# Convolution, FFN, differential attention and mixture-of-experts trunk over 256 tokens

A Trainium2 kernel in Tile, and a series of changes to it. Each change is traced through the code, then its result is given.

The kernel carries two 128-token tiles in `xs` through a convolution mixer, a dense FFN, differential attention and a routed mixture of experts. Attention weights land by DMA in rooms of `rawp`, are split into high and low parts in rooms of `split`, and enter PSUM by the three matmuls of `mm3`. Inside `tc.manual_schedule(engines={PE, ACT, DVE})` those engines follow the code, and `ATTENTION` and `ROUTE` give each event a position between matmuls, sixteen per weight block. Expert weights are prefetched by `fetch` into a ring of 22 rooms whose pools are named by `ORDER`. Each expert gathers up to 96 slots in groups of 32, `wide`, `down` and, for the last chunk of the last expert, `down_last` multiply them, and tracked accesses to tiles order engines against each other.

## The inputs

The reference program's inputs, by name, type and shape:

~~~text
x: float32 [1, 256, 1024]
ln_mix: float32 [2, 1024]
ln_ffn: float32 [2, 1024]
conv_w_in: float32 [1, 1024, 3072]
conv_w: float32 [1, 3, 1024]
conv_w_out: float32 [1, 1024, 1024]
ln_kv: float32 [1024]
w_kv: float32 [1024, 2048]
k_norm: float32 [64]
attn_w_q: float32 [1, 1024, 1024]
q_norm: float32 [1, 64]
lam_params: float32 [1, 4, 64]
sub_norm: float32 [1, 128]
attn_w_o: float32 [1, 1024, 1024]
ffn_w_gu: float32 [1, 1024, 5632]
ffn_w_down: float32 [1, 2816, 1024]
router_w: float32 [1, 1024, 8]
moe_w_gu: float32 [1, 8, 1024, 7168]
moe_w_down: float32 [1, 8, 3584, 1024]
~~~

## The kernel

This version passes the check below. Parts that the changes do not touch are left out, as marked.

~~~python
import math
from contextlib import ExitStack
from functools import partial
import concourse.bass as bass
import concourse.tile as tile
from concourse import mybir
from concourse._compat import with_exitstack
from concourse.masks import make_identity
F32 = mybir.dt.float32
F32R = mybir.dt.float32r
I32 = mybir.dt.int32
AF = mybir.ActivationFunctionType
ALU = mybir.AluOpType
AX = mybir.AxisListType
PSUM = bass.MemoryType.PSUM
P = 128
EPS = 1e-6
NEG = -1e30
CUTS = [(0, 512), (512, 512)]
SPLIT, RAW, ROOMS, PAIRS = 4, 5, 7, 5
ORDER = "YYYBBXXXBBXXBYYSSSSXHH"
WARM, N_WARM = 14, (0, 1, 1)
GROUP, GROUPS, AT_ONCE = 32, 3, 2
AT_FIRST = 6
SLOTS = GROUP * GROUPS
TURNS = [0, 5, 1, 2, 6, 3, 4, 7]
LIGHT = 5
CONV = [6, 7, 10, 13]
ATTENTION = [
    0, 4, 7, 15, 9, 19.01, 21.01, 27.01, 26, 28, 27, 32.01, 32, 34, 39, 41, 42, 50, 53.5, 65, 46.01, 48.01, 53, 57,
    66.3, 74, 77.5, 40, 49.5, 52, 70, 56, 63.01, 56.01, 64, 66.02, 72.01, 71, 75.02, 75.04, 76.5, 79, 84, 78.3,
    81.02, 86, 89.5, 91.5, 89, 98, 72, 81.01, 88.5, 100, 77, 83, 82.01, 93, 92, 98.01, 96.01, 103, 102.5, 105.01,
    105, 118, 10, 10.01, 11, 17.01, 17, 19, 20, 21, 27.02, 31, 27.03, 31.02, 31.01, 33, 37, 37.01, 41.01, 41.02, 44,
    44.01, 46, 46.005, 48, 48.005, 58, 58.01, 60, 60.01, 62, 62.01, 64.01, 64.02, 75, 75.01, 76, 76.001, 78, 78.01,
    80, 80.01, 90, 90.01, 94, 94.01, 94.02, 94.03, 95, 96, 105.02, 111, 111.01, 111.03, 111.02, 111.04, 114, 114.01]
ROUTE = [
    121, 124, 122, 124.01, 122.01, 125, 124.02, 125.01, 124.03, 128.0, 125.03, 128.05, 127, 128.06, 128.02, 128.1,
    128.11, 125.02, 128.01, 128.03, 128.3, 128.31, 128.12, 128.13, 128.17, 128.18, 128.32, 128.33, 128.04, 128.19,
    128.08, 128.09, 128.14, 128.15, 128.22, 128.24, 128.26, 128.28, 128.23, 128.25, 128.27, 128.29, 121.01, 128.16,
    128.21, 128.07, 128.2]
@with_exitstack
def trunk(ctx: ExitStack, tc: tile.TileContext, x, ln_mix, ln_ffn, conv_w_in, conv_w, conv_w_out,
          ln_kv, w_kv, k_norm, attn_w_q, q_norm, lam_params, sub_norm, attn_w_o, ffn_w_gu,
          ffn_w_down, router_w, moe_w_gu, moe_w_down, out):
    nc = tc.nc
    D = x.shape[2]
    KD = D // P
    NT = x.shape[1] // P
    NE = moe_w_gu.shape[1]
    FE = moe_w_down.shape[2]
    F = ffn_w_down.shape[1]
    PE, ACT, DVE = mybir.EngineType.PE, mybir.EngineType.Activation, mybir.EngineType.DVE
    LAM_INIT = 0.8 - 0.6 * math.exp(-0.3)
    assert NT == 2 and KD == 8
    const = ctx.enter_context(tc.tile_pool(name="const", bufs=1))
    small = ctx.enter_context(tc.tile_pool(name="small", bufs=4))
    psum = ctx.enter_context(tc.tile_pool(name="psum", bufs=4, space=PSUM))
    split = ctx.enter_context(tc.tile_pool(name="split", bufs=SPLIT))
    rawp = ctx.enter_context(tc.tile_pool(name="raw", bufs=RAW))
    hTp = ctx.enter_context(tc.tile_pool(name="hT", bufs=3))
    pairs = ctx.enter_context(tc.tile_pool(name="pairs", bufs=PAIRS))
    rooms = ctx.enter_context(tc.tile_pool(name="rooms", bufs=ROOMS))
    n_ = [0]
    def nm(s):
        n_[0] += 1
        return f"{s}_{n_[0]}"
    def room(*dims, dt=F32, pool=rooms):
        t = pool.tile([P, 2048], F32, tag="raw", name=nm("room"))
        t = t.bitcast(dt) if dt is not F32 else t
        names = "abc"[:len(dims)]
        spec = f"p ({' '.join(names)}) -> p {' '.join(names)}"
        return t[:, :math.prod(dims)].rearrange(spec, **dict(zip(names, dims)))
    def bank(tag="B"):
        return psum.tile([P, 512], F32, tag=tag, name=nm("ps" + tag))
    def bank3(tag="B"):
        return bank(tag).rearrange("p (a b) -> p a b", b=P)
    def col_src(w, c0, n):
        return w.rearrange("(k p) n -> p k n", p=P)[:, :, c0:c0 + n]
    def row_src(w, r0, n):
        return w[r0:r0 + n].rearrange("(k p) n -> p k n", p=P)
    def load(src, pieces=1, pool=None):
        if not isinstance(src, tuple):
            m = src.shape[1] // 2
            src = (src[:, :m], src[:, m:])
        got = []
        for part in src:
            a, b = part.shape[1:]
            v = room(a, b, pool=pool() if pool else rawp)
            s = a // pieces
            for i in range(pieces):
                nc.sync.dma_start(v[:, i * s:(i + 1) * s], part[:, i * s:(i + 1) * s])
            got += [v[:, i] for i in range(a)]
        return got
    def in_split():
        r = room(2, 1024, dt=F32R, pool=split)
        return r[:, 0], r[:, 1]
    def in_room():
        r = room(2, 1024, dt=F32R, pool=pairs)
        return r[:, 0], r[:, 1]
    places = [[in_room] * 4, [in_split] * 4]
    def quarter(v, g, place):
# ... lines 102 to 105 left out
        def to_hi(j=None):
            if j is None and g is None:
                nc.scalar.activation(hi[:, :n * b], whole, AF.Copy)
            else:
                for j in range(n) if j is None else [j]:
                    nc.scalar.activation(got[j][0], v[j], AF.Copy, scale=1.0 if g is None else g[:, j:j + 1])
# ... lines 112 to 121 left out
        return got, to_hi, to_lo
    def quarters(v, g=None):
        places.append(places.pop(0))
        per = max(1, 1024 // v[0].shape[1])
        return [quarter(v[i:i + per], None if g is None else g[:, i:i + per], place)
                for i, place in zip(range(0, len(v), per), places[0])]
# ... lines 128 to 135 left out
    def mm3(ps, xh, xl, wh, wl, first, last):
        nc.tensor.matmul(ps, xh, wh, start=first, stop=False)
        nc.tensor.matmul(ps, xl, wh, start=False, stop=False)
        nc.tensor.matmul(ps, xh, wl, start=False, stop=last)
    def run_at(at, i):
        for p, f in at:
            if p == i:
                f()
    def cols(ps, xT, w, outer="k", at=()):
        n = len(w)
        w0 = w[0][0].shape[1]
        ts_ = range(len(ps))
        order = [(t, k) for k in range(n) for t in ts_] if outer == "k" else [(t, k) for t in ts_ for k in range(n)]
        for i, (t, k) in enumerate(order):
            run_at(at, i)
            xh, xl = xT(t)
            mm3(ps[t][:, :w0], xh[:, k], xl[:, k], *w[k], k == 0, k == n - 1)
    def rows(acc, aT, w, first, last, outer="all", f0=0, at=(), cuts=CUTS):
        n = len(w)
        ts_, hs_ = range(len(acc)), range(len(cuts))
        if outer == "all":
            seq = [(t, h, k) for k in range(n) for t in ts_ for h in hs_]
        else:
            hs = [(h, k) for h in hs_ for k in range(n)]
            ks = [(h, k) for k in range(n) for h in hs_]
            seq = [(t, h, k) for t in ts_ for h, k in (ks if outer[t] == "k" else hs)]
        for i, (t, h, k) in enumerate(seq):
            run_at(at, i)
            c, m = cuts[h]
            s = slice(c, c + m)
            wh, wl = (i[:, s] for i in w[k])
            mm3(acc[t][h][:, :m], aT[t][0][:, f0 + k], aT[t][1][:, f0 + k], wh, wl,
                first and k == 0, last and k == n - 1)
    xs = [const.tile([P, D], F32, tag=f"x{t}", name=f"x{t}") for t in range(NT)]
    def load_x(t):
        nc.sync.dma_start(xs[t], x[0, t * P:(t + 1) * P, :])
    def rows_of(src):
        return src.rearrange("j (k p) -> (j k) p", p=P)
    misc = room(2, 1024)
# ... lines 175 to 188 left out
    wr = const.tile([P, KD, NE], F32, tag="wr", name="wr")
    nc.sync.dma_start(wr, router_w[0].rearrange("(k p) e -> p k e", p=P))
    ident = const.tile([P, P], F32, tag="ident", name="ident")
    make_identity(nc, ident)
    mhalf = const.tile([P, 16], F32, tag="mhalf", name="mhalf")
    nc.vector.memset(mhalf, -0.5)
    def turned(rows_, name):
        n = rows_.shape[0]
        got = const.tile([P, n], F32, tag=name, name=name)
        pw = bank()
        nc.tensor.transpose(pw[:, :n], rows_, ident[:n, :n])
        nc.vector.tensor_copy(got, pw[:, :n])
        return got
# ... lines 202 to 204 left out
    neg_lam = const.tile([P, 1], F32, tag="nlam", name="neg_lam")
    def late_consts():
# ... lines 207 to 210 left out
        ls = small.tile([P, 2], F32, tag="ls", name="ls", bufs=1)
        nc.vector.tensor_reduce(ls, lpm, axis=AX.X, op=ALU.add)
        le = small.tile([P, 2], F32, tag="le", name="le", bufs=1)
# ... lines 214 to 217 left out
    def rstd_of(ss, n, scale, pre=None):
        r = small.tile([P, 16], F32, tag="rstd", name=nm("rstd"), bufs=6)[:, :n]
# ... lines 220 to 227 left out
    def evac(hi, lo, ps):
        nc.scalar.activation(hi, ps, AF.Copy)
        nc.vector.tensor_sub(lo, ps, hi.bitcast(F32))
    def evac_by(hi, lo, ps, g):
        nc.scalar.activation(hi, ps, AF.Copy, scale=g)
        nc.vector.scalar_tensor_tensor(lo, ps, g, hi.bitcast(F32), op0=ALU.mult, op1=ALU.subtract)
    def rms(xt):
        ss = small.tile([P, 1], F32, tag="ss", name=nm("ss"))
        nc.scalar.activation(misc[:, 1], xt, AF.Square, accum_out=ss)
        return rstd_of(ss, 1, 1.0 / D)
    def new_T():
        t = room(2, KD, P, dt=F32R, pool=hTp)
        return t[:, 0], t[:, 1]
    def untransposed(t):
        return t.rearrange("p k n -> p (k n)")
    def residual(acc, t, h):
        s = slice(h * 512, h * 512 + 512)
        nc.vector.tensor_add(xs[t][:, s], acc[t][h], xs[t][:, s])
    def accs(n=NT):
        return [[bank("A") for _ in range(2)] for _ in range(n)]
    class Norm:
        def __init__(self):
            self.hT, self.r = {}, {}
        def half(self, t, b, acc=None):
            if acc:
                residual(acc, t, b)
# ... lines 254 to 260 left out
        def of(self, t):
            return self.hT[t]
        def turn(self, t, b, acc=None):
            def run():
                with tc.high_priority():
                    self.half(t, b, acc)
            return run
        def rms(self, t):
            def run():
                self.r[t] = rms(xs[t])
            return run
    w = conv_w_in[0]
    N = Norm()
# ... lines 274 to 282 left out
    bc_, uz_ = room(2, NT, 512), room(2, NT, 512)
    def in_tile(c0, at=(), v=None):
        ps = [bank("A") for _ in range(NT)]
        cols(ps, N.of, halves(load(col_src(w, c0, 512)) if v is None else v, g_mix0), "t", at)
        return ps
    def to_T(src, dst):
        pt = bank3()
        for k in range(4):
            nc.tensor.transpose(pt[:, k], src[:, k * P:(k + 1) * P], ident)
        nc.scalar.activation(dst, pt, AF.Copy)
    def to_bT(h, t, b):
        return lambda: to_T(b[t], bT[:, 4 * h:4 * h + 4, t * P:(t + 1) * P])
# ... lines 295 to 308 left out
    def scaled(ps, i):
        got = [bc_[:, i, t] for t in range(NT)]
        for t in range(NT):
            nc.scalar.activation(got[t], ps[t], AF.Copy, scale=N.r[t])
        return got
# ... lines 314 to 333 left out
    N = Norm()
# ... lines 335 to 370 left out
        def turn_act(n=n, act=act, aT=aT, gi=gi):
            for t in range(NT):
                aT.append(glu_T(act[t], n, aT_[gi % 2][:, t, 0], aT_[gi % 2][:, t, 1]))
# ... lines 374 to 382 left out
    N = N2
    places[:] = [[in_split] * 4]
    local = ctx.enter_context(tc.tile_pool(name="local", bufs=2, reuse_waits="tile"))
# ... lines 386 to 393 left out
    mask = local.tile([P, 512], F32, tag="ah", name="mask", bufs=1)[:, :2 * P]
# ... lines 395 to 397 left out
    class Normed:
        def __init__(self, ps, groups, width, pre):
# ... lines 400 to 403 left out
            ss = small.tile([P, 8], F32, tag="gss", name=nm("gss"))[:, :groups]
            nc.vector.tensor_reduce(ss, sq.rearrange("p (g w) -> p g w", w=width), axis=AX.X, op=ALU.add)
            self.r = rstd_of(ss, groups, 1.0 / width, pre)
        def scale(self):
            g, w = self.groups, self.width
            self.kn = local.tile([P, 512], F32, tag="act", name=nm("kn"), bufs=3)
            nc.vector.tensor_tensor(self.kn.rearrange("p (g w) -> p g w", w=w),
                                    self.ps.rearrange("p (g w) -> p g w", w=w),
                                    self.r[:, :, None].to_broadcast([P, g, w]), op=ALU.mult)
        def turn(self, g, hi, lo):
            pt = bank3()
            for k in range(4):
                nc.tensor.transpose(pt[:, k], self.kn[:, k * P:(k + 1) * P], ident)
            evac_by(hi, lo, pt, g)
    class Heads:
        def __init__(self, ps, g, room):
            self.ps, self.g, self.n = ps, g, {}
            self.h, self.l = room[:, 0], room[:, 1]
        def norm(self, t):
            def run():
                self.n[t] = Normed(self.ps[t], 8, 64, N.r[t].to_broadcast([P, 8]))
            return run
        def scale(self, t):
            return lambda: self.n[t].scale()
        def turn(self, t):
            s = slice(t * P, (t + 1) * P)
            return lambda: self.n[t].turn(self.g, self.h[:, :, s], self.l[:, :, s])
    def value(ps, t, room):
        return lambda: evac_by(room[:, 2 * t], room[:, 2 * t + 1], ps[t], N.r[t])
    class Softmax:
        def __init__(self, q, k, t):
            self.q, self.k, self.t, self.nk = q, k, t, (t + 1) * P
            self.mx = small.tile([P, 8], F32, tag="mx", name=nm("mx"))
            self.sm = {}
        def scores(self, h0, n):
            q, k, nk = self.q, self.k, self.nk
            qs = slice(self.t * P, (self.t + 1) * P)
            def run():
                ps = [bank(), bank()]
                for h in range(h0, h0 + n):
                    for c in range(2):
                        d = slice(c * 64, c * 64 + 64)
                        mm3(ps[c][:, (h - h0) * nk:(h - h0 + 1) * nk], q.h[d, h, qs], q.l[d, h, qs],
                            k.h[d, h, :nk], k.l[d, h, :nk], True, True)
                for h in range(h0, h0 + n):
                    for c in range(2):
                        s = weights[self.t][:, h, c]
                        nc.vector.tensor_tensor_reduce(
                            out=s, in0=ps[c][:, (h - h0) * nk:(h - h0 + 1) * nk], in1=mask[:, 2 * P - nk:],
                            scale=1.0, scalar=-3.0e38, op0=ALU.add, op1=ALU.max,
                            accum_out=self.mx[:, 2 * h + c:2 * h + c + 1])
                        self.sm[h, c] = s
            return run
        def join(self):
            nmx = small.tile([P, 8], F32, tag="nmx", name=nm("nmx"))
            nc.vector.tensor_scalar(nmx, self.mx, -1.0, None, op0=ALU.mult)
            se = small.tile([P, 8], F32, tag="se", name=nm("se"))
            for h in range(4):
                for c in range(2):
                    j = 2 * h + c
                    s = self.sm[h, c]
                    nc.scalar.activation(s, s, AF.Exp, bias=nmx[:, j:j + 1], accum_out=se[:, j:j + 1])
            self.se = se
        def joined(self):
            se = self.se
            self.r = small.tile([P, 4], F32, tag=f"r{self.t}", name=nm("r"), bufs=2)
            nc.vector.reciprocal(self.r, se[:, 0::2])
            c = small.tile([P, 4], F32, tag="c", name=nm("c"))
            nc.vector.reciprocal(c, se[:, 1::2])
            nc.vector.scalar_tensor_tensor(c, c, neg_lam, se[:, 0::2], op0=ALU.mult, op1=ALU.mult)
            self.c = c
        def combine(self):
            c = self.c
            p0, p1 = (weights[self.t][:, :, i] for i in range(2))
            for h in range(4):
                nc.scalar.activation(self.sm[h, 1], self.sm[h, 1], AF.Copy, scale=c[:, h:h + 1])
            nc.gpsimd.tensor_tensor(p0, p0, p1, op=ALU.add)
        def turn(self):
            n = self.t + 1
            self.ph, self.pl = probs[self.t][:, 0], probs[self.t][:, 1]
            for b in range(n):
                pt = bank3()
                for j in range(4):
                    h, kb = divmod(4 * b + j, n)
                    nc.tensor.transpose(pt[:, j], self.sm[h, 0][:, kb * P:(kb + 1) * P], ident)
                evac(self.ph[:, 4 * b:4 * b + 4], self.pl[:, 4 * b:4 * b + 4], pt)
    mixed = {}
    def mix(sm, v, i):
        def run():
            n = sm.t + 1
            po = bank()
            for h in range(4):
                s = slice(h * P, (h + 1) * P)
                for kb in range(n):
                    vh, vl = v[:, 2 * kb], v[:, 2 * kb + 1]
                    mm3(po[:, s], sm.ph[:, h * n + kb], sm.pl[:, h * n + kb], vh[:, s], vl[:, s],
                        kb == 0, kb == n - 1)
            mixed[i, sm.t] = Normed(po, 4, P, sm.r)
        return run
    def out_s(i, t):
        return lambda: mixed[i, t].scale()
    def out_T(i, t):
        return lambda: mixed[i, t].turn(g_o, oT[t][0][:, 4 * i:4 * i + 4], oT[t][1][:, 4 * i:4 * i + 4])
    chunks = [(f, min(2048, FE - f)) for f in range(0, FE, 2048)]
    ring, ahead = [0], []
    ring_ = []
    def new_room():
        if len(ring_) < len(ORDER):
            i = ORDER[len(ring_)]
            ring_.append(last_x if len(ring_) == ORDER.rindex("X") else room(2048, pool={"X": rooms, "Y": pairs, "B": rawp, "S": split, "H": hTp}[i]))
        ring[0] += 1
        return ring_[(ring[0] - 1) % len(ORDER)]
    def by_rows(t):
        return t.rearrange("p (i n) -> p i n", i=2)
    def gate_up_rooms(w, f, n, up):
        src = w.rearrange("(k p) (two n) -> two k p n", p=P, two=2)[up][:, :, f:f + n]
        return [[(slice(0, n), src[k])] for k in range(KD)]
    def down_rooms(w, f, n, apart=False):
        src = w[f:f + n].rearrange("(r p i) n -> r p i n", p=P, i=2)
        if apart:
            return [[(slice(i * D, i * D + D), src[r][:, i]) for i in range(2)] for r in range(n // 256)]
        return [[(None, src[r])] for r in range(n // 256)]
    def load_room(parts):
        r = new_room()
        for c, src in parts:
            nc.sync.dma_start(by_rows(r) if c is None else r[:, c], src)
        return r
    def in_order(experts_, fast=False):
# ... lines 532 to 547 left out
    def weights_of(e):
        if e == 0:
            return moe_w_gu[0, 0], moe_w_down[0, 0]
        return tuple(w[0, bass.ds(numbers[e], 1)].rearrange("o d n -> (o d) n") for w in (moe_w_gu, moe_w_down))
    def all_rooms():
        return in_order((weights_of(e) for e in range(NE)), True)
    srcs = all_rooms()
    def fetch(n):
        for _ in range(n):
            ahead.append(load_room(next(srcs)))
    wq = attn_w_q[0]
    src = [(w_kv, 0, g_kv), (wq, 0, g_mix1), (w_kv, 512, g_kv), (wq, 512, g_mix1), (w_kv, D, g_kv),
           (w_kv, D + 512, g_kv)]
    ps_ = [[bank("A") for _ in range(NT)] for _ in src]
    w_ = [quarters(load(col_src(w, c, 512)), g) for w, c, g in src[:2]]
    fetch(3)
    w_ += [quarters(load(col_src(w, c, 512)), g) for w, c, g in src[2:]]
    w_ += [quarters(load(row_src(attn_w_o[0], f, 512))) for f in (0, 512)]
    k0, q0, k1, q1 = (Heads(ps_[i], g, heads[r]) for i, g, r in ((0, g_k, 0), (1, g_q, 1), (2, g_k, 2), (3, g_q, 0)))
    s00, s01, s10, s11 = (Softmax(q, k, t) for q, k in ((q0, k0), (q1, k1)) for t in range(NT))
    v0, v1 = values
    oT = [new_T() for _ in range(NT)]
    def part(i, j, f):
        return lambda: w_[i][j][f]()
    events = (
        N.turn(1, 0, acc), N.turn(1, 1, acc), N.rms(0), N.rms(1),
        k0.norm(0), k0.norm(1), k0.scale(0), k0.turn(0), k0.scale(1), k0.turn(1),
        q0.norm(0), q0.norm(1), q0.scale(0), q0.turn(0), q0.scale(1), q0.turn(1),
        s00.scores(0, 4), s00.join, s00.joined, s00.combine, s01.scores(0, 2), s01.scores(2, 2), s01.join, s01.joined, s01.combine,
        s00.turn, s01.turn,
        k1.norm(0), k1.norm(1), k1.scale(0), k1.turn(0), k1.scale(1), k1.turn(1),
        q1.norm(0), q1.norm(1), q1.scale(0), q1.turn(0), q1.scale(1), q1.turn(1),
        s10.scores(0, 4), s10.join, s10.joined, s10.combine, s11.scores(0, 2), s11.scores(2, 2), s11.join, s11.joined, s11.combine,
        s10.turn, s11.turn,
        value(ps_[4], 0, v0), value(ps_[4], 1, v0), value(ps_[5], 0, v1), value(ps_[5], 1, v1),
        mix(s00, v0, 0), mix(s01, v0, 0), out_s(0, 0), out_T(0, 0), out_s(0, 1), out_T(0, 1),
        mix(s10, v1, 1), mix(s11, v1, 1), out_s(1, 0), out_T(1, 0), out_s(1, 1), out_T(1, 1),
        *(part(i, j, f) for i in range(1, 8) for j in range(4) for f in (1, 2)))
    events = list(zip(ATTENTION, events))
    def at(i):
        n = {8: 16, 10: 16}.get(i, 1)
        return [((math.floor(p) - 16 * i) // n, f) for p, f in sorted(events, key=lambda e: e[0])
                if 16 * i <= p < 16 * i + 16]
    def of_(i):
        return [p for q in w_[i] for p in q[0]]
    iota = local.tile([P, NT * P], F32, tag="iota", name="iota", bufs=1)
    nc.gpsimd.iota(iota, pattern=[[1, NT * P]], base=1, channel_multiplier=0,
                   allow_small_or_imprecise_dtypes=True)
    info = [small.tile([P, 2], F32, tag=f"info{t}", name=f"info{t}", bufs=1) for t in range(NT)]
    for t in range(NT):
        nc.gpsimd.iota(info[t][:, :1], pattern=[[1, 1]], base=t * P + 1, channel_multiplier=1,
                       allow_small_or_imprecise_dtypes=True)
    dram = ctx.enter_context(tc.tile_pool(name="dram", bufs=1, space=bass.MemoryType.DRAM))
    before = dram.tile([NT * P, D], F32, name="before")
    ones = local.tile([P, P], F32, tag="ones", name="ones", bufs=1)
    nc.gpsimd.memset(ones, 1.0)
    lower = local.tile([P, NE, NE], F32, tag="lower", name="lower", bufs=1)
    nc.gpsimd.memset(lower, 1.0)
# ... lines 606 to 613 left out
    posm = local.tile([P, NT, NE], F32, tag="posm", name="posm", bufs=1)
    gate = local.tile([P, NT, NE], F32, tag="gate", name="gate", bufs=1)
    ranks = {}
    def lights(key, p=slice(0, P)):
# ... lines 618 to 620 left out
        gt = small.tile([P, NE, NE], F32, tag="gt", name=nm("gt"), bufs=2)
        nc.vector.tensor_tensor(gt[p], other, own, op=ALU.is_gt)
        eq = small.tile([P, NE, NE], F32, tag="eq", name=nm("eq"), bufs=2)
# ... lines 624 to 626 left out
        ranks[0] = rank = small.tile([P, NE], F32, tag="rank", name=nm("rank"))
        nc.vector.tensor_reduce(rank[p], gt[p], axis=AX.X, op=ALU.add)
        light = small.tile([P, NE], F32, tag="light", name=nm("light"), bufs=1)
        nc.vector.tensor_scalar(light[p], rank[p], LIGHT - 0.5, float(GROUP), op0=ALU.is_gt, op1=ALU.mult)
        return light
    class Route:
        def __init__(self, t):
            self.t = t
            self.hf = hf[t].rearrange("p (k n) -> p k n", n=P)
            self.ss = small.tile([P, 2], F32, tag="ss2", name=nm("ss"))
        def residual(self, b):
            residual(acc2, self.t, b)
            if b:
                nc.sync.dma_start(before[self.t * P:self.t * P + P], xs[self.t])
        def turn(self, b):
            self.pt = bank3()
            for k in range(4):
                nc.tensor.transpose(self.pt[:, k], xs[self.t][:, (4 * b + k) * P:(4 * b + k + 1) * P], ident)
        def turned(self, b):
            nc.scalar.activation(self.hf[:, 4 * b:4 * b + 4], self.pt, AF.Copy)
        def rms(self):
            for b in range(2):
                nc.scalar.activation(hf[0][:, :512], xs[self.t][:, b * 512:b * 512 + 512], AF.Square,
                                     accum_out=self.ss[:, b:b + 1])
            nc.gpsimd.tensor_tensor(self.ss[:, 0:1], self.ss[:, 0:1], self.ss[:, 1:2], op=ALU.add)
            self.rstd = rstd_of(self.ss[:, 0:1], 1, 1.0 / D)
            nc.gpsimd.tensor_copy(info[self.t][:, 1:], self.rstd)
        def products(self, b):
            if b == 0:
                self.pl = bank()
            for k in range(4 * b, 4 * b + 4):
                nc.tensor.matmul(self.pl[:, :NE], self.hf[:, k], wr[:, k], start=k == 0, stop=k == KD - 1)
        def choose(self):
            self.lg = pl = small.tile([P, NE], F32, tag="lg", name=nm("lg"))
# ... lines 661 to 663 left out
            gt = small.tile([P, NE, NE], F32, tag="gt", name=nm("gt"), bufs=2)
            nc.vector.tensor_tensor(gt, other, own, op=ALU.is_gt)
            eq = small.tile([P, NE, NE], F32, tag="eq", name=nm("eq"), bufs=2)
# ... lines 667 to 669 left out
            rank = small.tile([P, NE], F32, tag="rank", name=nm("rank"))
            nc.vector.tensor_reduce(rank, gt, axis=AX.X, op=ALU.add)
            self.sel = local.tile([P, NE], F32, tag=f"sel{self.t}", name=nm("sel"), bufs=1)
            nc.vector.tensor_scalar(self.sel, rank, 2.0, None, op0=ALU.is_lt)
        def place(self):
            pp = bank()
            for t in range(self.t + 1):
                nc.tensor.matmul(pp[:, :NE], tri if t == self.t else ones, way[t].sel, start=t == 0, stop=t == self.t)
            self.pp = pp
        def placed(self):
            pp = self.pp
            nc.vector.scalar_tensor_tensor(posm[:, self.t], pp[:, :NE], 1.0, self.sel, op0=ALU.add, op1=ALU.mult)
        def fits(self):
            last = slice(P - 32, P)
            count, need = (small.tile([P, NE], F32, tag=i, name=nm(i), bufs=1) for i in ("count", "need"))
# ... lines 685 to 690 left out
            most = small.tile([P, 1], F32, tag="most", name=nm("most"), bufs=1)
            nc.vector.tensor_reduce(most[last], need[last], axis=AX.X, op=ALU.max)
            nc.vector.tensor_copy(first_i[last], most[last])
        def gates(self):
            nc.vector.tensor_scalar(self.lg, self.lg, self.rstd, None, op0=ALU.mult)
            mx = small.tile([P, 1], F32, tag="lmx", name=nm("lmx"))
            nc.vector.tensor_reduce(mx, self.lg, axis=AX.X, op=ALU.max, negate=True)
            self.e = small.tile([P, NE], F32, tag="e", name=nm("e"))
            nc.scalar.activation(self.e, self.lg, AF.Exp, bias=mx)
        def gated(self):
            e = self.e
            nc.vector.tensor_mul(e, e, self.sel)
            es = small.tile([P, 1], F32, tag="es", name=nm("es"))
            nc.vector.tensor_reduce(es, e, axis=AX.X, op=ALU.add)
            nc.vector.reciprocal(es, es)
            nc.vector.tensor_scalar(gate[:, self.t], e, es, None, op0=ALU.mult)
    first_i = small.tile([P, 1], I32, tag="firsti", name="first_i", bufs=1)
    way = [Route(t) for t in range(NT)]
    def twice_of(oh):
        nc.vector.tensor_copy(twice.rearrange("p (g i s) -> p g i s", g=2, i=2),
                              oh[:, :P // 2].rearrange("p (g s) -> p g s", g=2)[:, :, None, :]
                              .to_broadcast([P, 2, 2, GROUP]))
    class Gather:
        def __init__(self, pos, banks, at_once):
            self.pos, self.banks, self.n = pos, banks, at_once
            self.oh, self.ps = [], {}
            self.xe = xe_[0]
            xe_.append(xe_.pop(0))
        def one_hot(self, t):
            o = local.tile([P, P], F32, tag="oh", name=nm("oh"))
            nc.vector.tensor_scalar(o, iota[:, :P], self.pos[t], None, op0=ALU.is_equal)
            self.oh.append(o)
# ... lines 723 to 736 left out
        def turn(self, pb, t, groups):
            o = local.tile([P, P], F32, tag="oh", name=nm("oh"))
            nc.vector.tensor_scalar(o, iota[:, :P], self.pos[t], None, op0=ALU.is_equal)
            self.oh[t] = o
            if groups < GROUPS:
                twice_of(o)
                o = twice
            nc.tensor.transpose(pb[:, t * P:(t + 1) * P], o, ident)
        def back(self, pb, groups):
            self.way = local.tile([P, NT * P], F32, tag="back", name=nm("back"))
# ... lines 747 to 750 left out
            self.own = small.tile([P, 1], F32, tag="own", name=nm("own"))
# ... lines 752 to 756 left out
        def factors(self, pb):
            for g in range(GROUPS):
                nc.tensor.matmul(pb[:, g:g + 1], every[:, g], self.own, start=True, stop=True)
            self.r = small.tile([P, GROUPS], F32, tag="re", name=nm("re"))
            nc.vector.tensor_copy(self.r, pb[:, :GROUPS])
    class Fetch:
        r = None
        def __init__(self, pos, groups):
            self.pos, self.groups = pos, groups
            self.xe = xe_[0]
            xe_.append(xe_.pop(0))
        def one_hot(self):
            self.oh = []
            for t in range(NT):
                o = local.tile([P, P], F32, tag="oh", name=nm("oh"))
                nc.vector.tensor_scalar(o, iota[:, :P], self.pos[t], None, op0=ALU.is_equal)
                self.oh.append(o)
        def numbers(self):
# ... lines 775 to 783 left out
            got = small.tile([P, 4], F32, tag="got", name=nm("got"))
# ... lines 785 to 788 left out
            number = small.tile([P, 1], I32, tag="tokens", name=nm("tokens"))
# ... lines 790 to 793 left out
        def scale(self):
            self.way = local.tile([P, NT * P], F32, tag="back", name=nm("back"))
            nc.vector.tensor_scalar(self.way, iota, self.mine, None, op0=ALU.is_equal)
            m = self.groups * GROUP
            nc.scalar.activation(rows_[:m], rows_[:m], AF.Copy, scale=self.got[:m, 1:2])
        def turn(self, b):
            pt = misc_[b].rearrange("p (k n) -> p k n", n=P)
            for k in range(4):
                nc.tensor.transpose(pt[:, k], rows_[:, (4 * b + k) * P:(4 * b + k + 1) * P], ident)
            for k in range(4):
                dst, g = self.xe[:, 4 * b + k], g_ffn1[:, 4 * b + k:4 * b + k + 1]
                if k % 2:
                    nc.vector.tensor_scalar(dst, pt[:, k, :SLOTS], g, None, op0=ALU.mult)
                else:
                    nc.scalar.activation(dst, pt[:, k, :SLOTS], AF.Copy, scale=g)
        def first_steps(self):
            return [self.one_hot, self.numbers]
        def last_steps(self):
            return [lambda: (self.scale(), self.turn(0)), lambda: self.turn(1)]
    def pos_of(e):
        return [posm[:, t, e:e + 1] for t in range(NT)]
    xe_ = [keep[:, i * KD * SLOTS:(i + 1) * KD * SLOTS].rearrange("p (k s) -> p k s", s=SLOTS) for i in range(2)]
    every = keep[:, 2 * KD * SLOTS:2 * KD * SLOTS + GROUPS * P].rearrange("p (g n) -> p g n", n=P)
    twice = keep[:, 15 * P:]
    acc2 = accs()
    with tc.manual_schedule(engines={PE, ACT, DVE}):
        W0, W1 = way
        g0 = Gather(pos_of(0), [], AT_ONCE)
        for q in w_[0]:
            q[1]()
            q[2]()
        for i in range(6):
            cols(ps_[i], N.of, of_(i), "t", at(i))
        fetch(11)
        rows(acc2, oT, of_(6), True, False, "hk", 0, at(6))
        def warm(n):
            pw = bank()
            for _ in range(3 if n == 0 else 0):
                nc.tensor.transpose(pw[:, :P], ident, ident)
            for _ in range(n):
                nc.tensor.matmul(pw[:, :256], ident, xs[0][:, :256], start=True, stop=True)
        gu_, misc_ = [], []
        def take_banks():
            gu_.extend(bank("A") for _ in range(GROUPS))
            misc_.append(bank("A"))
            g0.banks += gu_ + misc_
        events += sorted(zip(ROUTE, (
            *(partial(f, b) for w in way for f in (w.residual, w.turn, w.turned, w.products) for b in range(2)),
            *(f for w in way for f in (w.rms, w.choose, w.place, w.placed, w.gates, w.gated)),
            *(partial(g0.one_hot, t) for t in range(NT)),
            *(partial(g0.products, b, t) for t in range(NT) for b in range(0, KD, AT_ONCE)),
            *(partial(g0.out, b) for b in range(0, KD, AT_ONCE)),
            *(partial(warm, n) for n in N_WARM), take_banks, way[-1].fits)),
            key=lambda e: e[0])
        rows(acc2, oT, of_(7), False, True, "kh", 4, at(7))
        fetch(4)
        run_at(at(8), 0)
    misc_.append(bank("B"))
    acc_ = [bank("B") for _ in range(GROUPS)]
    for g, (a, n) in enumerate(((0, P // 2), (0, P // 2), (P // 2, GROUP))):
        nc.gpsimd.tensor_copy(every[:, g].rearrange("p (j s) -> p j s", s=n),
                              ident[:, None, a:a + n].to_broadcast([P, P // n, n]))
    aT_e = [local.tile([P, 512], F32, tag="a" + i, name=nm("a" + i), bufs=1) for i in "hlm"]
    H = P // 2
    y_, rows_ = (untransposed(t).bitcast(F32) for t in new_T())
    nc.gpsimd.memset(y_[SLOTS:], 0.0)
    nc.gpsimd.memset(rows_[SLOTS:], 0.0)
    class Expert:
        def __init__(self, gather, gates, groups):
            self.gather, self.xe, self.gates, self.groups = gather, gather.xe, gates, range(groups)
        def wide(self, n, rooms_of, at=()):
            h = n // 4
            at_ = [slice(j * h, j * h + h) if n == 2048 else slice(j // 2 * 2 * h + j % 2, (j // 2 + 1) * 2 * h, 2)
                   for j in range(4)]
            for k in range(KD):
                r = rooms_of()
                run_at(at, k)
                for j in range(4):
                    nc.tensor.matmul(gu_[j // 2][j % 2 * H:j % 2 * H + H, :h], self.xe[:, k, :H], r[:, at_[j]],
                                     start=k == 0, stop=k == KD - 1)
                for j in range(4 if len(self.groups) == GROUPS else 0):
                    nc.tensor.matmul(gu_[2][32 * j:32 * j + 32, :h], self.xe[:, k, H:], r[:, at_[j]],
                                     start=k == 0, stop=k == KD - 1)
        def gated(self, n):
            h = n // 4
            self.s = []
            for g in self.groups:
                s = local.tile([P, 512], F32, tag="act", name=nm("act"), bufs=3)
                r = self.gather.r
                nc.scalar.activation(s[:, :h], gu_[g][:, :h], AF.Silu, scale=1.0 if r is None else r[:, g:g + 1])
                self.s.append(s)
        def act(self, n):
            h = n // 4
            for g, s in enumerate(self.s):
                r = self.gather.r
                if r is None:
                    nc.vector.tensor_mul(s[:, :h], gu_[g][:, :h], s[:, :h])
                else:
                    nc.vector.scalar_tensor_tensor(s[:, :h], gu_[g][:, :h], r[:, g:g + 1], s[:, :h],
                                                   op0=ALU.mult, op1=ALU.mult)
        def turn(self, n):
            h = n // 4
            for g in reversed(self.groups):
                ps = (misc_ + gu_[2:])[g]
                for c in range(h // P):
                    of = slice(c // 2 * 2 * P + c % 2, (c // 2 + 1) * 2 * P, 2) if n == 2048 else slice(c * P, c * P + P)
                    nc.tensor.transpose(ps[:, c * P:(c + 1) * P], self.s[g][:, of], ident)
                if g == 1:
                    nc.vector.tensor_copy(aT_e[g][:, :h], ps[:, :h])
                else:
                    nc.scalar.activation(aT_e[g][:, :h], ps[:, :h], AF.Copy)
        def block(self, n, g, i):
            if n == 2048:
                j, c = divmod(i, 4)
            else:
                j, c = i // 6 * 2 + i % 2, i % 6 // 2
            b, s = (2, j * GROUP) if g == 2 else (j // 2, j % 2 * H + g * GROUP)
            return aT_e[b][:, c * P + s:c * P + s + GROUP]
        def down_last(self, n, rooms_of):
            m = n // P
            for i in range(m):
                if i % 2 == 0:
                    r = rooms_of()
                for h in range(2):
                    for g in self.groups:
                        j = 2 * h + (i + g) % 2
                        c = i % 2 * D + h * 512
                        nc.tensor.matmul(acc_[g][32 * j:32 * j + 32], self.block(n, g, i), r[:, c:c + 512],
                                         start=False, stop=i >= m - 2)
        def take_last(self):
# ... lines 924 to 928 left out
            for h in range(2):
                c = slice(h * 512, h * 512 + 512)
                for t in range(NT):
                    po = (misc_ + gu_)[2 * h + t]
                    nc.tensor.matmul(po, self.gather.way[:, t * P:(t + 1) * P], y[:, c], start=True, stop=True)
                    nc.vector.scalar_tensor_tensor(xs[t][:, c], po, self.gates[t], xs[t][:, c], op0=ALU.mult, op1=ALU.add)
                store(h * 512, 512)
        def down(self, n, part, rooms_of, first=False, last=False):
            for i in part:
                r = rooms_of()
# ... lines 939 to 953 left out
        def add(self, h, t):
            po = misc_[t]
            s = slice(h * 512, h * 512 + 512)
            nc.tensor.matmul(po, self.gather.way[:, t * P:(t + 1) * P], y_[:, s], start=True, stop=True)
            nc.vector.scalar_tensor_tensor(xs[t][:, s], po, self.gates[t], xs[t][:, s], op0=ALU.mult, op1=ALU.add)
    def store(c=0, n=D):
        for t in range(NT):
            queue = nc.scalar if t and c + n == D else nc.sync
            queue.dma_start(out[0, t * P:(t + 1) * P, c:c + n], xs[t][:, c:c + n])
# ... lines 963 to 1021 left out
    most_i = small.tile([P, 1], I32, tag="mosti", name="most_i", bufs=1)
    number_i = small.tile([P, NE], I32, tag="numberi", name="number_i", bufs=1)
    room_for = small.tile([P, NE], F32, tag="roomfor", name="room_for", bufs=1)
    by_turn = [small.tile([P, 2, NE], F32, tag=f"byturn{t}", name=f"by_turn{t}", bufs=1) for t in range(NT)]
    def late():
# ... lines 1027 to 1029 left out
        cnt = small.tile([P, NE], F32, tag="cnt", name="cnt", bufs=1)
        nc.vector.tensor_copy(cnt, pc[:, :NE])
        key = small.tile([P, NE], F32, tag="key", name="key", bufs=1)
# ... lines 1033 to 1038 left out
        most = small.tile([P, 1], F32, tag="most", name=nm("most"), bufs=1)
        nc.vector.tensor_reduce(most, cnt, axis=AX.X, op=ALU.max)
        nc.vector.tensor_copy(most_i, most)
        whose = small.tile([P, NE, NE], F32, tag="whose", name="whose", bufs=1)
        for i, r in enumerate(TURNS):
            nc.vector.tensor_scalar(whose[:, i], rank, float(r), None, op0=ALU.is_equal)
        def in_turn(to, of):
            p = small.tile([P, NE, NE], F32, tag="gt", name=nm("gt"), bufs=2)
            nc.vector.tensor_tensor(p, whose, of[:, None, :].to_broadcast([P, NE, NE]), op=ALU.mult)
            nc.vector.tensor_reduce(to, p, axis=AX.X, op=ALU.add)
        number = small.tile([P, NE], F32, tag="number", name="number", bufs=1)
# ... lines 1050 to 1067 left out
    given, there = list(ahead), (ring[0], list(xe_))
    def program(groups):
        ring[0], xe_[:] = there
        ahead, srcs = list(given), all_rooms()
        for _ in given:
            next(srcs)
        def next_room():
            return ahead.pop(0) if ahead else load_room(next(srcs))
# ... lines 1076 to 1078 left out
    def overflow():
        for more in range(0, NT * P - (GROUPS - 1) * GROUP, SLOTS):
            ctr = small.tile([P, 1], F32, tag="ctr", name=nm("ctr"), bufs=1)
            nc.vector.memset(ctr, 1.0)
            with tc.For_i(0, NE, 1) as i:
                me = small.tile([P, NE], F32, tag="me", name=nm("me"), bufs=1)
                nc.vector.tensor_scalar(me, iota[:, :NE], ctr, None, op0=ALU.is_equal)
                nc.vector.tensor_scalar(ctr, ctr, 1.0, None, op0=ALU.add)
                after = small.tile([P, NT, NE], F32, tag="after", name=nm("after"), bufs=1)
                nc.vector.scalar_tensor_tensor(after, posm, -float(more), room_for[:, None, :].to_broadcast([P, NT, NE]),
                                               op0=ALU.add, op1=ALU.subtract)
                pg_ = small.tile([P, 2, NT, NE], F32, tag="pg", name=nm("pg_"), bufs=1)
                for j, src in enumerate((after, gate)):
                    nc.vector.tensor_tensor(pg_[:, j], src, me[:, None, :].to_broadcast([P, NT, NE]), op=ALU.mult)
                one = small.tile([P, 2, NT], F32, tag="one", name=nm("one"), bufs=1)
# ... lines 1094 to 1111 left out
_INS = ['x', 'ln_mix', 'ln_ffn', 'conv_w_in', 'conv_w', 'conv_w_out', 'ln_kv', 'w_kv', 'k_norm', 'attn_w_q',
        'q_norm', 'lam_params', 'sub_norm', 'attn_w_o', 'ffn_w_gu', 'ffn_w_down', 'router_w', 'moe_w_gu',
        'moe_w_down']
_OUTS = [((1, 256, 1024), 'float32')]
def kernel(**inputs):
# ... lines 1117 to 1123 left out
    for name in _INS:
        a = _np.ascontiguousarray(inputs[name])
        arrays[f"in_{name}_dram"] = a
        args.append(nc.dram_tensor(f"in_{name}_dram", a.shape, _mybir.dt.from_np(a.dtype), kind="ExternalInput").ap())
    for i, (shape, dtype) in enumerate(_OUTS):
        dt = _mybir.dt.from_np(_np.dtype(dtype))
        args.append(nc.dram_tensor(f"out_{i}_dram", shape, dt, kind="ExternalOutput").ap())
# ... lines 1131 to 1136 left out
~~~

## The check

Each version is built for the chip and then run in the instruction-level simulator with its race detector on. The run must end, and the outputs must be finite and agree with the reference within bounds. A version can fail by a data race (a PSUM bank conflict among them), a semaphore race, a deadlock, NaN or inf, wrong values, a read of memory that it has not written, or a refusal by the build. The simulator fills memory that was never written with NaN and refuses most reads of bytes that still belong to an earlier tile. Tile gives a tile its slot at its first write; tiles of one tag take their slots in the order in which the code first writes them, while other ready work may be reordered; a deadlock over slots is found when the kernel is built.

## Change 1, to the kernel above

~~~diff
--- before.py
+++ after.py
@@ -850,9 +850,9 @@
         run_at(at(8), 0)
     misc_.append(bank("B"))
     acc_ = [bank("B") for _ in range(GROUPS)]
-    for g, (a, n) in enumerate(((0, P // 2), (0, P // 2), (P // 2, GROUP))):
-        nc.gpsimd.tensor_copy(every[:, g].rearrange("p (j s) -> p j s", s=n),
-                              ident[:, None, a:a + n].to_broadcast([P, P // n, n]))
+    for g in range(GROUPS):
+        nc.gpsimd.tensor_copy(every[:, g].rearrange("p (j s) -> p j s", s=GROUP),
+                              ident[:, None, g * GROUP:(g + 1) * GROUP].to_broadcast([P, P // GROUP, GROUP]))
     aT_e = [local.tile([P, 512], F32, tag="a" + i, name=nm("a" + i), bufs=1) for i in "hlm"]
     H = P // 2
     y_, rows_ = (untransposed(t).bitcast(F32) for t in new_T())
@@ -907,8 +907,7 @@
                 j, c = divmod(i, 4)
             else:
                 j, c = i // 6 * 2 + i % 2, i % 6 // 2
-            b, s = (2, j * GROUP) if g == 2 else (j // 2, j % 2 * H + g * GROUP)
-            return aT_e[b][:, c * P + s:c * P + s + GROUP]
+            return aT_e[g][:, c * P + j * GROUP:c * P + (j + 1) * GROUP]
         def down_last(self, n, rooms_of):
             m = n // P
             for i in range(m):
~~~

The change fills `every` in 32-column blocks for every group and makes `block` read `aT_e[g]` at `j * GROUP`, leaving the matmuls of `wide` as they were. Two things are to be checked: whether `block` reads each group's slots where `wide` and `turn` put them, and whether `factors` gives every partition of `gu_[g]` the factor of the slot that `wide` computes there.

`wide` writes column block `j` to `gu_[j // 2][j % 2 * H:j % 2 * H + H, :h]` from `self.xe[:, k, :H]`, with `H` equal to 64. So `gu_[0]` holds block 0 of slots 0 to 63 on partitions 0 to 63 and block 1 on the upper half; `gu_[1]` holds blocks 2 and 3. `turn` transposes bank `g` into `aT_e[g]`, so partition p becomes column p. For `g` 0 and `j` 1, `block` now returns columns 32 to 63 of `aT_e[0]`, which are block 0 of slots 32 to 63. `down_last` multiplies them by the weight rows of block 1 and adds the product into `acc_[0]`, which collects slots 0 to 31.

In `factors`, column p of `every[:, g]` is now column 32g + p % 32 of `ident`. Partition 32 of `gu_[0]` holds slot 32 and receives the factor of slot 0. This second fault reaches only an expert whose `self.gather.r` is set. The first mixes tokens and weight rows in every expert, so the output is wrong.

Verdict: it gives wrong values.

Result: the version gave wrong values.

~~~text
output 0 (1, 256, 1024): relative error 1.809e-01 (under 2e-2 is asked for); farthest at (0, 222, 25): -5.326262474060059 for -2.187131881713867
~~~

## Change 2, to the kernel above

~~~diff
--- before.py
+++ after.py
@@ -850,9 +850,9 @@
         run_at(at(8), 0)
     misc_.append(bank("B"))
     acc_ = [bank("B") for _ in range(GROUPS)]
-    for g, (a, n) in enumerate(((0, P // 2), (0, P // 2), (P // 2, GROUP))):
-        nc.gpsimd.tensor_copy(every[:, g].rearrange("p (j s) -> p j s", s=n),
-                              ident[:, None, a:a + n].to_broadcast([P, P // n, n]))
+    for g in range(GROUPS):
+        nc.gpsimd.tensor_copy(every[:, g].rearrange("p (j s) -> p j s", s=GROUP),
+                              ident[:, None, g * GROUP:(g + 1) * GROUP].to_broadcast([P, P // GROUP, GROUP]))
     aT_e = [local.tile([P, 512], F32, tag="a" + i, name=nm("a" + i), bufs=1) for i in "hlm"]
     H = P // 2
     y_, rows_ = (untransposed(t).bitcast(F32) for t in new_T())
@@ -868,12 +868,11 @@
             for k in range(KD):
                 r = rooms_of()
                 run_at(at, k)
-                for j in range(4):
-                    nc.tensor.matmul(gu_[j // 2][j % 2 * H:j % 2 * H + H, :h], self.xe[:, k, :H], r[:, at_[j]],
-                                     start=k == 0, stop=k == KD - 1)
-                for j in range(4 if len(self.groups) == GROUPS else 0):
-                    nc.tensor.matmul(gu_[2][32 * j:32 * j + 32, :h], self.xe[:, k, H:], r[:, at_[j]],
-                                     start=k == 0, stop=k == KD - 1)
+                for g in self.groups:
+                    x = self.xe[:, k, g * GROUP:(g + 1) * GROUP]
+                    for j in range(4):
+                        nc.tensor.matmul(gu_[g][32 * j:32 * j + 32, :h], x, r[:, at_[j]],
+                                         start=k == 0, stop=k == KD - 1)
         def gated(self, n):
             h = n // 4
             self.s = []
@@ -907,8 +906,7 @@
                 j, c = divmod(i, 4)
             else:
                 j, c = i // 6 * 2 + i % 2, i % 6 // 2
-            b, s = (2, j * GROUP) if g == 2 else (j // 2, j % 2 * H + g * GROUP)
-            return aT_e[b][:, c * P + s:c * P + s + GROUP]
+            return aT_e[g][:, c * P + j * GROUP:c * P + (j + 1) * GROUP]
         def down_last(self, n, rooms_of):
             m = n // P
             for i in range(m):
~~~

The change gives each group its own bank in `wide`, with column block `j` on partitions `32 * j`, and rewrites `every` and `block` for that layout. Two things are to be checked: whether `wide`, `every` and `block` place every slot and column block alike for both values of `n`, and whether each `start=True` in `wide` clears only the quadrant that its own accumulation owns.

`wide` puts slot 32g + s of column block `j` on partition 32j + s of `gu_[g]`. `turn` makes that partition the column of each 128-wide piece `c`, and `block` reads `aT_e[g]` at `c * P + j * GROUP`. `factors` yields entry 32g + p % 32 of `self.own` on partition p, the slot standing there. For `n == 2048`, `at_[j]` starts at 512j and `turn` takes every second column, so `divmod(i, 4)` names rows 256(i // 2) + 2p + i % 2. For the other `n`, `at_[j]` itself steps by 2, and `i // 6 * 2 + i % 2` with `i % 6 // 2` names the same rows. `down_rooms` lays its rows out as `(r p i)`, which agrees. With two groups, `turn` writes and `block` reads `aT_e[0]` and `aT_e[1]` alone.

The Trainium skill's PSUM page says that a group's first matmul clears the written bits of its 2 KiB bank on the quadrants it writes. Each pair (`g`, `j`) has its own 32-partition quadrant of a bank, twelve in all, so no `start=k == 0` clears another's sum.

Verdict: it passes the check.

Result: the version passed the check.

## Change 3, to the kernel above

~~~diff
--- before.py
+++ after.py
@@ -18,7 +18,7 @@
 NEG = -1e30
 CUTS = [(0, 512), (512, 512)]
 SPLIT, RAW, ROOMS, PAIRS = 4, 5, 7, 5
-ORDER = "YYYBBXXXBBXXBYYSSSSXHH"
+ORDER = "BBYYYXXXBBXXBYYSSSSXHH"
 WARM, N_WARM = 14, (0, 1, 1)
 GROUP, GROUPS, AT_ONCE = 32, 3, 2
 AT_FIRST = 6
~~~

The change moves two `B` letters to the front of `ORDER`, so that `fetch(3)` takes two rooms of `rawp` and one of `pairs`. Two things are to be checked: whether the slots of `rawp` that remain let the later loads of `w_` proceed while those rooms are held, and whether the count of each letter and the place of `last_x` still suit the pools.

`fetch(3)` now writes two rooms of `rawp` after the four rooms of `w_[0]` and `w_[1]`, and experts read them only after the attention. Of `RAW` 5 slots, 3 remain for the loads of `w_[2]` to `w_[7]`, two rooms each, twelve rooms in order. A raw room is freed by the `to_hi` and `to_lo` of its own two quarters. `ATTENTION` places all eight conversions of `w_[i]` before any of `w_[i + 1]`, so no conversion ever needs more than the two rooms of one load. Their `split` slots come back from PE's matmuls on the block before, whose conversions are already made. Three slots therefore suffice, and the second `B` room waits only for the conversions of one room of `w_[0]`, which open the manual schedule.

The string still has 5 `B`, 5 `Y`, 6 `X`, 4 `S` and 2 `H` in 22 places, and `ORDER.rindex("X")` stays 19. After `fetch(11)` five `B` and four `Y` rooms are taken under either order, and the `Y` rooms are taken no earlier. The loads keep their sequence in `ahead`, so each expert receives the same weights.

Verdict: it passes the check.

Result: the version passed the check.

## Change 4, on top of change 2

~~~diff
--- before.py
+++ after.py
@@ -27,12 +27,12 @@
 LIGHT = 5
 CONV = [6, 7, 10, 13]
 ATTENTION = [
-    0, 4, 7, 15, 9, 19.01, 21.01, 27.01, 26, 28, 27, 32.01, 32, 34, 39, 41, 42, 50, 53.5, 65, 46.01, 48.01, 53, 57,
-    66.3, 74, 77.5, 40, 49.5, 52, 70, 56, 63.01, 56.01, 64, 66.02, 72.01, 71, 75.02, 75.04, 76.5, 79, 84, 78.3,
-    81.02, 86, 89.5, 91.5, 89, 98, 72, 81.01, 88.5, 100, 77, 83, 82.01, 93, 92, 98.01, 96.01, 103, 102.5, 105.01,
-    105, 118, 10, 10.01, 11, 17.01, 17, 19, 20, 21, 27.02, 31, 27.03, 31.02, 31.01, 33, 37, 37.01, 41.01, 41.02, 44,
-    44.01, 46, 46.005, 48, 48.005, 58, 58.01, 60, 60.01, 62, 62.01, 64.01, 64.02, 75, 75.01, 76, 76.001, 78, 78.01,
-    80, 80.01, 90, 90.01, 94, 94.01, 94.02, 94.03, 95, 96, 105.02, 111, 111.01, 111.03, 111.02, 111.04, 114, 114.01]
+    0, 4, 7, 15, 9, 19.01, 21.01, 27.01, 26, 26.01, 27, 32.01, 32, 34, 39, 41, 42, 44, 49, 46, 46.01, 54, 55, 75.03,
+    68, 40, 53.02, 52, 70, 56, 63.01, 56.01, 64, 66.02, 72.01, 71, 75.02, 75.04, 75.05, 75.06, 76, 81.02, 86, 90.01,
+    89, 98, 72, 81.01, 92.01, 100, 76.01, 83, 82.01, 93, 92, 98.01, 96.01, 103, 103.01, 105.01, 105, 118, 10, 10.01,
+    11, 17.01, 17, 19, 20, 21, 27.02, 31, 27.03, 31.02, 31.01, 33, 37, 37.01, 41.01, 41.02, 48, 48.02, 48.01, 48.03,
+    53, 53.01, 61, 63, 63.02, 63.03, 64.01, 66.01, 66, 67, 75, 75.01, 78, 79, 79.01, 81, 82, 83.01, 89.01, 90, 94,
+    94.01, 94.02, 94.03, 95, 96, 105.02, 111, 111.01, 111.03, 111.02, 111.04, 114, 114.01]
 ROUTE = [
     121, 124, 122, 124.01, 122.01, 125, 124.02, 125.01, 124.03, 128.0, 125.03, 128.05, 127, 128.06, 128.02, 128.1,
     128.11, 125.02, 128.01, 128.03, 128.3, 128.31, 128.12, 128.13, 128.17, 128.18, 128.32, 128.33, 128.04, 128.19,
@@ -463,9 +463,6 @@
                     j = 2 * h + c
                     s = self.sm[h, c]
                     nc.scalar.activation(s, s, AF.Exp, bias=nmx[:, j:j + 1], accum_out=se[:, j:j + 1])
-            self.se = se
-        def joined(self):
-            se = self.se
             self.r = small.tile([P, 4], F32, tag=f"r{self.t}", name=nm("r"), bufs=2)
             nc.vector.reciprocal(self.r, se[:, 0::2])
             c = small.tile([P, 4], F32, tag="c", name=nm("c"))
@@ -573,11 +570,11 @@
         N.turn(1, 0, acc), N.turn(1, 1, acc), N.rms(0), N.rms(1),
         k0.norm(0), k0.norm(1), k0.scale(0), k0.turn(0), k0.scale(1), k0.turn(1),
         q0.norm(0), q0.norm(1), q0.scale(0), q0.turn(0), q0.scale(1), q0.turn(1),
-        s00.scores(0, 4), s00.join, s00.joined, s00.combine, s01.scores(0, 2), s01.scores(2, 2), s01.join, s01.joined, s01.combine,
+        s00.scores(0, 4), s00.join, s00.combine, s01.scores(0, 2), s01.scores(2, 2), s01.join, s01.combine,
         s00.turn, s01.turn,
         k1.norm(0), k1.norm(1), k1.scale(0), k1.turn(0), k1.scale(1), k1.turn(1),
         q1.norm(0), q1.norm(1), q1.scale(0), q1.turn(0), q1.scale(1), q1.turn(1),
-        s10.scores(0, 4), s10.join, s10.joined, s10.combine, s11.scores(0, 2), s11.scores(2, 2), s11.join, s11.joined, s11.combine,
+        s10.scores(0, 4), s10.join, s10.combine, s11.scores(0, 2), s11.scores(2, 2), s11.join, s11.combine,
         s10.turn, s11.turn,
         value(ps_[4], 0, v0), value(ps_[4], 1, v0), value(ps_[5], 0, v1), value(ps_[5], 1, v1),
         mix(s00, v0, 0), mix(s01, v0, 0), out_s(0, 0), out_T(0, 0), out_s(0, 1), out_T(0, 1),
~~~

The change folds `joined` into `join`, drops its four entries from `events`, and gives `ATTENTION` new positions. Two things are to be checked: whether `zip(ATTENTION, events)` gives every event a position after the events that produce its inputs, and whether the last reads of the shared `weights`, `probs` and `heads` come before the events that overwrite them.

`events` now has 118 entries and `ATTENTION` 118 numbers, so `zip` drops nothing. `k0.turn` stands at 27.01 and 26.01 and `q0.turn` at 34 and 41, before `s00.scores` at 42 and `s01.scores` at 46. `k1.turn` at 70 and 63.01 and `q1.turn` at 72.01 and 75.02 precede `s10.scores` at 75.04 and `s11.scores` at 76. Each `join` now sets `self.r` and `self.c` itself and precedes its `combine`: 44 and 49, 54 and 55, 75.05 and 75.06, 86 and 90.01. The values for `mix` come at 72 and 81.01 before 76.01 and 83, then at 92.01 and 100 before 96.01 and 103.

`weights[0]` is last read by `s00.turn` at 75.03 and rewritten at 75.04; `weights[1]` is read at 68 and rewritten at 76. `probs` are read by `mix` at 76.01 and 83 and rewritten at 89 and 98. `heads[0]` passes from `k0`, last read at 46.01, to `q1`, first written at 72.01. Every read precedes its overwriting event, and each softmax `turn`, at 75.03, 68, 89 and 98, follows its `combine`. The conversions of `w_[3]` to `w_[6]` move too: each quarter is still converted before its first matmul step, for instance quarter 3 of `w_[3]` at 53.01 before step 54, and its `split` slot comes from a step of the block before that lies no later than its position.

Verdict: it passes the check.

Result: the version passed the check.

## Change 5, to the kernel above

~~~diff
--- before.py
+++ after.py
@@ -28,7 +28,7 @@
 CONV = [6, 7, 10, 13]
 ATTENTION = [
     0, 4, 7, 15, 9, 19.01, 21.01, 27.01, 26, 28, 27, 32.01, 32, 34, 39, 41, 42, 50, 53.5, 65, 46.01, 48.01, 53, 57,
-    66.3, 74, 77.5, 40, 49.5, 52, 70, 56, 63.01, 56.01, 64, 66.02, 72.01, 71, 75.02, 75.04, 76.5, 79, 84, 78.3,
+    66.3, 74, 78.2, 40, 49.5, 52, 70, 56, 63.01, 56.01, 64, 66.02, 72.01, 71, 75.02, 75.04, 76.5, 79, 84, 76.6,
     81.02, 86, 89.5, 91.5, 89, 98, 72, 81.01, 88.5, 100, 77, 83, 82.01, 93, 92, 98.01, 96.01, 103, 102.5, 105.01,
     105, 118, 10, 10.01, 11, 17.01, 17, 19, 20, 21, 27.02, 31, 27.03, 31.02, 31.01, 33, 37, 37.01, 41.01, 41.02, 44,
     44.01, 46, 46.005, 48, 48.005, 58, 58.01, 60, 60.01, 62, 62.01, 64.01, 64.02, 75, 75.01, 76, 76.001, 78, 78.01,
~~~

The change moves two positions in `ATTENTION`: `s01.turn` from 77.5 to 78.2 and `s11.scores(0, 2)` from 78.3 to 76.6. Two things are to be checked: whether `q1.turn(1)` and `k1.turn(1)` have written the heads that `s11.scores(0, 2)` reads, and whether `s01.turn` has read its part of `weights[1]` before `s11.scores(0, 2)` writes there.

`s11` is built from `q1` and `k1`. Their `turn` events stand at 72.01 and 75.02 for `q1` and at 70 and 63.01 for `k1`. All four precede 76.6, so the heads that `s11.scores(0, 2)` reads are complete.

`s01` and `s11` both have `t` equal to 1, and `scores` writes `s = weights[self.t][:, h, c]`, so both use `weights[1]`. `s01.combine` at 66.3 leaves the combined probabilities in `weights[1][:, :, 0]`. At 76.6, `s11.scores(0, 2)` overwrites heads 0 and 1 with scores plus `mask`, for which `NEG = -1e30` stands. Only at 78.2 does `s01.turn` transpose `self.sm[h, 0]`. The tracked accesses follow the code, so for heads 0 and 1 it takes the raw masked scores into `probs[1]`. `mix(s01, v0, 0)` at 83 multiplies them by the values, which gives numbers near 1e30 in `po` for every query that has a masked key. `Normed` then needs the sum of squares of `po` per head; 1e60 lies beyond float32, so infinities arise in heads 0 and 1.

Verdict: it produces NaN or inf.

Result: the version produced NaN or inf.

~~~text
NonfiniteError: dt.float32@psB_409_3186_set:[[512, 128], [1, 512]]_acted has 32512 nonfinite elements, 49.609375%
~~~

## Change 6, on top of change 2

~~~diff
--- before.py
+++ after.py
@@ -906,7 +906,8 @@
                 j, c = divmod(i, 4)
             else:
                 j, c = i // 6 * 2 + i % 2, i % 6 // 2
-            return aT_e[g][:, c * P + j * GROUP:c * P + (j + 1) * GROUP]
+            b, s = (2, j * GROUP) if g == 2 else (j // 2, j % 2 * H + g * GROUP)
+            return aT_e[b][:, c * P + s:c * P + s + GROUP]
         def down_last(self, n, rooms_of):
             m = n // P
             for i in range(m):
~~~

The change makes `block` read groups 0 and 1 from `aT_e[j // 2]` at 64-column halves and group 2 from `aT_e[2]`, leaving `wide` and `every` alone. Two things are to be checked: whether the columns that `block` returns hold group `g` and column block `j` as `wide` and `turn` laid them out, and whether every `aT_e[b]` it reads is written when `groups` is below `GROUPS`.

In the version it starts from, `wide` writes `gu_[g][32 * j:32 * j + 32, :h]` from the 32 slots of group `g`. `turn` transposes bank `g` into `aT_e[g]`, so columns 32j to 32j + 31 of each piece `c` hold group `g` and column block `j`. `block` now reads `aT_e[j // 2]` at `j % 2 * H + g * GROUP` for groups 0 and 1. For `g` 0 and `j` 1 that is `aT_e[0]` from column 64, which holds block 2 of group 0. For `g` 0 and `j` 2 it is `aT_e[1]` from column 0, which holds block 0 of group 1. Of the eight pairs only (0, 0) and (1, 3) come out right. Group 2 is read correctly.

With two groups, `turn` writes `aT_e[1]` and `aT_e[0]`, and `j // 2` is 0 or 1, so nothing unwritten is read. The data is finite and misplaced: `down_last` multiplies columns of one block by the weight rows of another and adds one group's slots into the other's `acc_[g]`. The expert outputs are wrong for the tokens in slots 0 to 63.

Verdict: it gives wrong values.

Result: the version gave wrong values.

~~~text
output 0 (1, 256, 1024): relative error 1.805e-01 (under 2e-2 is asked for); farthest at (0, 222, 456): -1.4655542373657227 for -4.754157066345215
~~~

## Change 7, to the kernel above

~~~diff
--- before.py
+++ after.py
@@ -824,7 +824,8 @@
             q[2]()
         for i in range(6):
             cols(ps_[i], N.of, of_(i), "t", at(i))
-        fetch(11)
+        fetch(2)
+        fetch(12)
         rows(acc2, oT, of_(6), True, False, "hk", 0, at(6))
         def warm(n):
             pw = bank()
~~~

The change replaces `fetch(11)` before the `rows` call on `of_(6)` by `fetch(2)` and `fetch(12)`, so that three more rooms are fetched there. Two things are to be checked: whether the `S` rooms now taken leave `split` slots enough for the quarters of `w_[7]`, and whether the longer `ahead` list still agrees with `ring` and `srcs` when `program` resumes from `given` and `there`.

`fetch(3)` uses indices 0 to 2 of `ORDER`; `fetch(2)` and `fetch(12)` use 3 to 16, and 15 and 16 are `S`. These two `split` rooms are first written before `rows` on `of_(6)`, while the quarters of `w_[7]` get their first `to_hi` at 105.02, 111.01, 111.02 and 114. As the quarters of `w_[6]` are freed, the four slots go to two `S` rooms and quarters 0 and 1. Quarter 2 waits. The `S` rooms are read by expert matmuls behind `rows` on `of_(7)`. In that call `"kh"` makes token tile 0 need quarter 2 at step 4, while tile 1 reads quarters 0 and 1 again only from step 8. PE keeps code order, so no slot returns. The unconverted second raw room of `w_[7]` and the `B` rooms 3, 4, 8 and 9 fill `rawp`, and `B` room 12 waits too.

The lists agree: each room fetched advances `ring[0]`, `srcs` and `ahead` by one, 22 in all, and `program` skips one room per entry of `given`. The circle over `split` alone stops the build.

Verdict: it deadlocks.

Result: the version deadlocked.

~~~text
DeadlockException: Deadlock detected!
Tile room_322_2386 (needed by I-3477, InstActivation from kernel.py::108) is waiting for a slot of tag 'raw' of pool 'split' (bufs=4); all of that tag's slots are held by room_320_2384, room_321_2385, room_431_3334, room_432_3336.
Tile room_428_3328 (needed by I-3329, InstDMACopy from kernel.py::529) is waiting for a slot of tag 'raw' of pool 'raw' (bufs=5); all of that tag's slots are held by room_319_2382, room_419_3310, room_420_3312, room_424_3320, room_425_3322.
If the tiles on a line above must be live at the same time, raise bufs= for their tag or give some of them another tag.
  line 1132, in kernel: with _tile.TileContext(nc, schedule_with_timeline_sim=True) as tc:
~~~
